# A change to a kernel

A Trainium2 kernel in Tile. Each change is traced through the code before it is run; then its result is given, and at the end why.

## The reference

~~~python
import jax, jax.numpy as jnp
from jax import lax
import numpy as np
D_MODEL = 1024
BATCH = 1
SEQ = 1024
DEPTH = 2
SB_HEADS = 8
SB_HEAD_DIM = 64
SB_WIDTH = SB_HEADS * SB_HEAD_DIM
MLA_HEADS = 8
MLA_NOPE_DIM = 64
MLA_ROPE_DIM = 32
MLA_V_DIM = 64
MLA_QK_DIM = MLA_NOPE_DIM + MLA_ROPE_DIM
MLA_Q_RANK = 384
MLA_KV_RANK = 256
MLA_WIDTH = MLA_HEADS * MLA_V_DIM
D_FF = 4 * D_MODEL
BLOCK_Q = 128
ROPE_THETA = 10000.0
NORM_EPS = 1e-6
N_MOD = 6
IN_WIDTHS = (SB_WIDTH, SB_WIDTH, SB_WIDTH, MLA_Q_RANK, MLA_KV_RANK, MLA_ROPE_DIM, D_MODEL, D_MODEL)
IN_DIM = sum(IN_WIDTHS)
kernel_name = "hybrid_stickbreaking_mla_sqrelu_adaln"
def _rms_norm(x, g):
    xf = x.astype(jnp.float32)
    y = xf * lax.rsqrt(jnp.mean(xf * xf, axis=-1, keepdims=True) + NORM_EPS)
    return y.astype(x.dtype) * g
def _split_cols(p, widths):
    outs, start = [], 0
    for w in widths:
        outs.append(p[..., start:start + w])
        start += w
    return outs
def _rope_tables(positions):
    inv_freq = 1.0 / (ROPE_THETA ** (jnp.arange(0, MLA_ROPE_DIM, 2, dtype=jnp.float32) / MLA_ROPE_DIM))
    ang = positions.astype(jnp.float32)[..., None] * inv_freq
    return jnp.cos(ang), jnp.sin(ang)
def _apply_rope(t, cos, sin):
    half = t.shape[-1] // 2
    t1, t2 = t[..., :half], t[..., half:]
    cs = cos[:, :, None, :].astype(t.dtype)
    sn = sin[:, :, None, :].astype(t.dtype)
    return jnp.concatenate([t1 * cs - t2 * sn, t2 * cs + t1 * sn], axis=-1)
def _stick_breaking_weights(z, mask):
    log_fail = jnp.where(mask, jax.nn.log_sigmoid(-z), 0.0)
    later = lax.cumsum(log_fail, axis=3, reverse=True) - log_fail
    return jnp.where(mask, jnp.exp(jax.nn.log_sigmoid(z) + later), 0.0)
def _softmax_weights(z, mask):
    return jax.nn.softmax(jnp.where(mask, z, -jnp.inf), axis=-1)
def _causal_block_attention(q, k, v, weight_fn, strict):
    seq = q.shape[1]
    scale = q.shape[-1] ** -0.5
    outs = []
    for t0 in range(0, seq, BLOCK_Q):
        end = t0 + BLOCK_Q
        z = jnp.einsum('bqhd,bkhd->bhqk', q[:, t0:end].astype(jnp.float32),
                       k[:, :end].astype(jnp.float32)) * scale
        t_idx = t0 + jnp.arange(BLOCK_Q)[:, None]
        s_idx = jnp.arange(end)[None, :]
        mask = (s_idx < t_idx) if strict else (s_idx <= t_idx)
        w = weight_fn(z, mask)
        outs.append(jnp.einsum('bhqk,bkhd->bqhd', w.astype(v.dtype), v[:, :end]))
    return jnp.concatenate(outs, axis=1)
def setup_inputs(seed: int = 0) -> dict:
    key = jax.random.key(seed)
    ks = jax.random.split(key, 20)
    def nrm(k, shape, fan_in):
        return jax.random.normal(k, shape, jnp.float32) * (fan_in ** -0.5)
    def gain(k, shape):
        return 1.0 + 0.05 * jax.random.normal(k, shape, jnp.float32)
    x = jax.random.normal(ks[0], (BATCH, SEQ, D_MODEL), jnp.float32)
    c = jax.random.normal(ks[1], (BATCH, D_MODEL), jnp.float32)
    offsets = jax.random.randint(ks[2], (BATCH, 1), 0, 1024, dtype=jnp.int32)
    positions = (offsets + jnp.arange(SEQ, dtype=jnp.int32)[None, :]).astype(jnp.int32)
    return {
        "x": x,
        "c": c,
        "positions": positions,
        "w_ada": nrm(ks[3], (DEPTH, D_MODEL, N_MOD * D_MODEL), D_MODEL),
        "b_ada": 0.02 * jax.random.normal(ks[4], (DEPTH, N_MOD * D_MODEL), jnp.float32),
        "g_mix_norm": gain(ks[5], (DEPTH, D_MODEL)),
        "w_in": nrm(ks[6], (DEPTH, D_MODEL, IN_DIM), D_MODEL),
        "g_q_lat": gain(ks[7], (DEPTH, MLA_Q_RANK)),
        "w_q_up": nrm(ks[8], (DEPTH, MLA_Q_RANK, MLA_HEADS * MLA_QK_DIM), MLA_Q_RANK),
        "g_kv_lat": gain(ks[9], (DEPTH, MLA_KV_RANK)),
        "w_kv_up": nrm(ks[10], (DEPTH, MLA_KV_RANK, MLA_HEADS * (MLA_NOPE_DIM + MLA_V_DIM)), MLA_KV_RANK),
        "w_sb_out": nrm(ks[11], (DEPTH, SB_WIDTH, D_MODEL), SB_WIDTH),
        "w_mla_out": nrm(ks[12], (DEPTH, MLA_WIDTH, D_MODEL), MLA_WIDTH),
        "w_mix_out": nrm(ks[13], (DEPTH, D_MODEL, D_MODEL), D_MODEL),
        "g_mlp_norm": gain(ks[14], (DEPTH, D_MODEL)),
        "w_up": nrm(ks[15], (DEPTH, D_MODEL, D_FF), D_MODEL),
        "w_down": nrm(ks[16], (DEPTH, D_FF, D_MODEL), D_FF),
        "g_final": gain(ks[17], (D_MODEL,)),
    }
def reference(x, c, positions, w_ada, b_ada, g_mix_norm, w_in, g_q_lat, w_q_up,
              g_kv_lat, w_kv_up, w_sb_out, w_mla_out, w_mix_out, g_mlp_norm,
              w_up, w_down, g_final):
    B, S, _ = x.shape
    cos, sin = _rope_tables(positions)
    c_act = jax.nn.silu(c)
    for l in range(DEPTH):
        mod = (c_act @ w_ada[l] + b_ada[l])[:, None, :]
        shift1, scale1, gate1, shift2, scale2, gate2 = jnp.split(mod, N_MOD, axis=-1)
        h = _rms_norm(x, g_mix_norm[l]) * (1.0 + scale1) + shift1
        p = h @ w_in[l]
        q_sb, k_sb, v_sb, q_lat, kv_lat, k_rope, gate_sb, gate_mla = _split_cols(p, IN_WIDTHS)
        o_sb = _causal_block_attention(
            q_sb.reshape(B, S, SB_HEADS, SB_HEAD_DIM),
            k_sb.reshape(B, S, SB_HEADS, SB_HEAD_DIM),
            v_sb.reshape(B, S, SB_HEADS, SB_HEAD_DIM),
            _stick_breaking_weights, strict=True)
        o_sb = o_sb.reshape(B, S, SB_WIDTH) @ w_sb_out[l]
        q = (_rms_norm(q_lat, g_q_lat[l]) @ w_q_up[l]).reshape(B, S, MLA_HEADS, MLA_QK_DIM)
        kv = (_rms_norm(kv_lat, g_kv_lat[l]) @ w_kv_up[l]).reshape(
            B, S, MLA_HEADS, MLA_NOPE_DIM + MLA_V_DIM)
        k_nope, v_mla = kv[..., :MLA_NOPE_DIM], kv[..., MLA_NOPE_DIM:]
        q_full = jnp.concatenate(
            [q[..., :MLA_NOPE_DIM], _apply_rope(q[..., MLA_NOPE_DIM:], cos, sin)], axis=-1)
        k_pe = _apply_rope(k_rope[:, :, None, :], cos, sin)
        k_full = jnp.concatenate(
            [k_nope, jnp.broadcast_to(k_pe, (B, S, MLA_HEADS, MLA_ROPE_DIM))], axis=-1)
        o_mla = _causal_block_attention(q_full, k_full, v_mla, _softmax_weights, strict=False)
        o_mla = o_mla.reshape(B, S, MLA_WIDTH) @ w_mla_out[l]
        merged = jax.nn.sigmoid(gate_sb) * o_sb + jax.nn.sigmoid(gate_mla) * o_mla
        x = x + gate1 * (merged @ w_mix_out[l])
        h = _rms_norm(x, g_mlp_norm[l]) * (1.0 + scale2) + shift2
        x = x + gate2 * (jnp.square(jax.nn.relu(h @ w_up[l])) @ w_down[l])
    return _rms_norm(x, g_final)
_drawn_inputs = setup_inputs
def setup_inputs(seed=0):
    import zlib
    import numpy as np
    out = dict(_drawn_inputs(seed))
    spreads = {}
    factors = {'g_q_lat': 8.0, 'g_kv_lat': 5.706}
    for name, (base, spread) in spreads.items():
        noise = np.random.default_rng([zlib.crc32(name.encode()), seed]).standard_normal(out[name].shape)
        drawn = base * np.exp(spread * noise) if base else spread * noise
        out[name] = __import__('jax').numpy.asarray(drawn.astype(out[name].dtype))
    for name, factor in factors.items():
        out[name] = (out[name] * factor).astype(out[name].dtype)
    return out
~~~

## The kernel

This version passes the check below. Parts that the changes do not touch are left out, as marked.

~~~python
import heapq
from contextlib import ExitStack
import numpy as np
import concourse.bass as bass
import concourse.tile as tile
from concourse import mybir
from concourse._compat import with_exitstack
F32 = mybir.dt.float32
F32R = mybir.dt.float32r
BF16 = mybir.dt.bfloat16
I32 = mybir.dt.int32
AF = mybir.ActivationFunctionType
# ... lines 13 to 16 left out
P = 128
S = 1024
D = 1024
KT = D // P
HALF = 512
DEPTH = 2
H = 8
HD = 64
QK_DIM = 96
QR = 384
KVR = 256
DFF = 4096
EPS = 1e-6
NEG = -1e30
# ... lines 31 to 36 stand in the diff
    return view.rearrange("(k p) c -> p k c", p=P)
class View:
    def __init__(self, tile, chain=(), dims=None, box=None):
        self.tile, self.chain = tile, chain
        if box is None:
            dims = [(i, 0, n) for i, n in enumerate(tile.shape)]
# ... lines 43 to 48 left out
    def __getitem__(self, key):
        chain = self.chain + (("__getitem__", (key,), {}),)
# ... lines 51 to 54 left out
        for i, (d, a, b) in enumerate(self.dims):
# ... lines 56 to 59 left out
            if k.step is None or k.step > 0:
                lo, hi, step = k.indices(b - a)
# ... lines 62 to 69 left out
    def rearrange(self, *a, **k):
        return self._then("rearrange", *a, **k)
# ... lines 72 to 82 left out
        self.cls, self.shape, self.dtype, self.name = cls, list(shape), dtype, name
# ... lines 84 to 91 left out
    def rearrange(self, *a, **k):
        return View(self).rearrange(*a, **k)
# ... lines 94 to 99 left out
        self.plan, self.name, self.slots, self.make = plan, name, list(slots), make
        self.tiles, self.next = [], 0
# ... lines 102 to 125 left out
        self.ops, self.tiles = [], []
# ... lines 127 to 130 left out
    def tile(self, cls, shape, dtype, name):
        t = PTile(cls, shape, dtype, name)
        self.tiles.append(t)
        return t
# ... lines 135 to 152 left out
        op.succs, op.news, op.tiles = [], [], []
# ... lines 154 to 358 left out
def width(v):
# ... lines 360 to 367 left out
def cost(eng, method, a, k, outs, ins):
# ... lines 369 to 372 left out
            n *= y - x
        return n * 4 / 360e3
    n = width(outs[0])
# ... lines 376 to 385 stand in the diff
        if isinstance(k.get("bias"), View):
            x += 0.093
        if k.get("accum_out") is not None:
            x += 0.093
        return x + n / 1200.0
    if eng == "DVE":
        if method == "reduce_max":
            n = width(ins[0])
        x = 0.069 + n / 960.0
        if method == "scalar_tensor_tensor" and len(ins) > 2:
            x += 0.06
        if method in ("tensor_scalar", "tensor_copy") and not psum:
            x = 0.069 + n / 1920.0 + (0.06 if len(ins) > 1 else 0)
# ... lines 399 to 404 stand in the diff
        self.halves = halves
    def __getitem__(self, key):
        return self.halves[key[1].start // HALF]
class Trunk:
    def __init__(self, ctx, tc, I, out):
        self.I, self.out = I, out
        self.nc = self.plan = Plan(tc.nc)
        e = ctx.enter_context
        sb = e(tc.tile_pool(name="sb", bufs=1))
        ps = e(tc.tile_pool(name="ps", bufs=1, space=PSUM))
        dr = e(tc.tile_pool(name="dr", bufs=1, space=DRAM))
        self.uid = 0
        self.mod = {}
        def maker(pool):
            return lambda t: pool.tile(t.shape, t.dtype, tag=t.slot or t.name, name=t.name)
        self.make_sb = maker(sb)
        self.const_cls = Cls(self.plan, "const", [], self.make_sb)
        self.dram_cls = Cls(self.plan, "dram", [], maker(dr))
        slots = [f"s{i}" for i in range(46)]
        self.hs, self.ws, self.V = slots[:16], slots[16:22], slots[22:]
        self.T = self.cls("T", [f"t{i}" for i in range(6)])
# ... lines 426 to 440 left out
    def cls(self, name, slots):
        return Cls(self.plan, name, slots, self.make_sb)
    def weight_slots(self, *more):
        self.W = {"raw": self.cls("raw", self.ws[:2]), "parts": self.cls("parts", self.ws[2:] + [*more])}
    def vcls(self, name, *idx):
        return self.cls(name, [self.V[i] for i in idx])
    def tile(self, cls, shape, dtype=F32):
        self.uid += 1
        return self.plan.tile(cls, list(shape), dtype, f"{cls.name}_{self.uid}")
    def const(self, shape, dtype=F32):
        return self.tile(self.const_cls, shape, dtype)
    def full(self, cls, dtype=F32):
        return self.tile(cls, [P, S], dtype)
    def tmp(self, dtype=F32):
        return self.tile(self.T, [P, HALF], dtype)
    def bank(self, tag, shape=(P, HALF)):
        return self.tile(self.B[tag], shape)
    def dt(self, shape):
        return self.tile(self.dram_cls, shape)
# ... lines 460 to 470 left out
        self.mask_c, self.mask_s = self.const([P, P], BF16), self.const([P, P], BF16)
# ... lines 472 to 479 left out
        nc, I = self.nc, self.I
# ... lines 481 to 483 left out
        ps = self.bank("mods")[:, :KT]
# ... lines 485 to 487 left out
        nc.scalar.copy(out=c, in_=ps)
# ... lines 489 to 494 left out
        nc, I = self.nc, self.I
# ... lines 496 to 503 left out
        ps = self.bank(bank)
# ... lines 505 to 512 left out
        nc, I = self.nc, self.I
# ... lines 514 to 517 left out
        for sl in HALVES:
# ... lines 519 to 552 left out
        src = ps[:, : 2 * nb : 2]
# ... lines 554 to 562 left out
        nc, I = self.nc, self.I
        if l not in self.mod:
            self.mod[l] = self.const([P, 48])
        def finish(m, c0, acc):
            hi, lo = (self.tile(self.A, [P, 256], F32R) for _ in range(2))
            nc.scalar.copy(out=hi, in_=acc)
            nc.gpsimd.tensor_sub(lo, acc, bc(hi))
            yield
            ps = self.bank("tp")
            for j in range(2):
                for i, t in enumerate((hi, lo)):
                    nc.tensor.matmul(
                        ps[:, 2 * j : 2 * j + 2], t[:, j * P : (j + 1) * P], self.ones[:, :2], start=i == 0, stop=i == 1
                    )
                    yield
            self.mod_sums(l, m * 8 + c0 // P, ps, 2)
            if c0 + 256 == D:
                self.mod_finish(l, m)
        before = iter(())
# ... lines 582 to 595 left out
        for _ in before:
# ... lines 597 to 601 left out
        nc, I = self.nc, self.I
# ... lines 603 to 683 left out
    def square_sum(self, acc, src, first, eng=None):
# ... lines 685 to 693 left out
        hi, lo = tmp(F32R), tmp(F32R)
        nc.scalar.copy(out=hi, in_=acc)
        nc.vector.tensor_sub(lo, acc, bc(hi))
        ps = self.bank("tp")
        nc.tensor.matmul(ps, self.ones, hi, start=True, stop=False)
        nc.tensor.matmul(ps, self.ones, lo, start=False, stop=True)
# ... lines 700 to 713 left out
        self.H = self.cls("H", self.hs)
        h = [[self.tile(self.H, [P, 2, HALF], F32R) for k in range(KT)] for _ in HALVES]
        self.hh, self.hl = ([Part([h[hf][k][:, i] for hf in range(2)]) for k in range(KT)] for i in range(2))
# ... lines 717 to 728 left out
        hi = self.hh[k][:, sl]
# ... lines 730 to 733 left out
    def norm_blocks(self, acc, xT, l, o, hf, cf, cb):
        nc = self.nc
        R = self.rstd(acc, D, self.tmp)
        mod, sl = self.mod[l], HALVES[hf]
        fs, hs = [], []
# ... lines 739 to 751 left out
    def split_block(self, f, cls):
        hi, lo = (self.tile(cls, [P, 2, HALF], F32R) for _ in range(2))
        self.nc.scalar.copy(out=hi, in_=f)
        self.nc.vector.tensor_sub(lo, f, bc(hi))
        return hi, lo
    def load_w(self, pieces, kt, width=P):
        raw = self.tile(self.W["raw"], [P, kt, width])
        for view, c0, c1 in pieces:
            self.nc.sync.dma_start(out=raw[:, :, c0:c1], in_=view)
        return self.split_w(raw, kt, width)
    def split_w(self, raw, kt, width=P):
        nc = self.nc
        hi, lo = (self.tile(self.W["parts"], [P, kt, width], F32R) for _ in range(2))
        nc.scalar.copy(out=hi, in_=raw)
# ... lines 766 to 773 left out
    def mm3(self, ps, w, xh, xl, sl, kt):
        for k in range(kt):
            self.mm3_k(ps, w, xh, xl, sl, k, kt)
    def product(self, a, b):
        ps = self.bank("pp")
# ... lines 779 to 789 stand in the diff
                for load, evac, m in jobs:
                    w = load()
                    ps = self.bank("pp")
                    self.mm3(ps[:m], w, xh, xl, sl, kt)
                    evac(ps, sl)
                    yield
        else:
            for load, evac, m in jobs:
                w = load()
                for sl in HALVES:
                    ps = self.bank("pp")
                    self.mm3(ps[:m], w, xh, xl, sl, kt)
                    evac(ps, sl)
                    yield
    def make_v(self, vd):
        nc = self.nc
        vT = self.full(self.c_vT)
        nc.sync.dma_start(out=vT, in_=vd)
        V = []
        for g in range(2):
            v = self.tile(self.c_V, [P, 4, 4, HD], F32R)
            ps = self.bank("tp", (P, 4, 2, HD))
# ... lines 812 to 818 left out
            hi, lo = v[:, :, 0:4:3, :], v[:, :, 1:3, :]
# ... lines 820 to 825 left out
        ps = self.bank("sc", (P, S))
# ... lines 827 to 851 left out
    def new_wt(self, Q):
        WT = []
        for g in range((2 * Q + 2 + 3) // 4):
            WT.append([self.tile(c, [P, 4, 256], F32R) for c in (self.c_wth, self.c_wtl)])
# ... lines 856 to 873 left out
        nc.scalar.copy(out=o[mine], in_=acc[other])
        nc.vector.tensor_add(o[mine], acc[mine], o[mine])
        nc.sync.dma_start(out=od[mine, Q * 256 : (Q + 1) * 256], in_=o[mine])
    def sb_weights(self, ps, j):
        nc = self.nc
        n = (j + 1) * P
        F, W = self.full(self.c_F), self.full(self.c_W)
# ... lines 881 to 884 left out
        nc.gpsimd.tensor_mul(W[:, : n - 1], W[:, : n - 1], F[:, 1:n])
        return W
    def mla_weights(self, ps, j):
        nc = self.nc
        n = (j + 1) * P
        scale = QK_DIM ** -0.5
        W = self.full(self.c_W)
        st = self.tile(self.ST, [P, 4])
        nc.vector.reduce_max(out=st[:, 0:1], in_=ps[:, :n], axis=AX)
        nc.vector.tensor_scalar(out=st[:, 1:2], in0=st[:, 0:1], scalar1=-scale, scalar2=None, op0=ALU.mult)
        nc.scalar.activation(
# ... lines 896 to 902 stand in the diff
        Ws, WTs = {}, {}
        passes = {}
        V = None
        LAG = 2
        for i in range(len(units) + LAG + 1):
            if i < len(units):
# ... lines 909 to 911 left out
                ps = self.scores(j, passes[h], mask)
                Ws[i] = weights(ps, j)
            if i == 0:
                V = v()
            if LAG <= i < len(units) + LAG:
# ... lines 917 to 919 left out
                self.transposes(Ws.pop(i - LAG), j, WTs[(h, j // 2)])
            if i >= LAG + 1:
                h, j = units[i - LAG - 1]
# ... lines 923 to 932 stand in the diff
        def evac(ps, sl):
            hi, lo = (tmp or self.tmp)(F32R), (tmp or self.tmp)(F32R)
            self.nc.scalar.copy(out=hi, in_=ps)
            self.nc.vector.tensor_sub(lo, ps, bc(hi))
            self.nc.sync.dma_start(out=d[0, :, sl], in_=bc(hi))
            self.nc.sync.dma_start(out=d[1, :, sl], in_=bc(lo))
        return evac
    def two(self):
        return self.dt([2, P, S])
    def layer(self, l, xT, ssq, before):
        nc, I = self.nc, self.I
        win = lambda c0, n=P: cols(I["w_in"][l, :, c0 : c0 + n])
        win_w = lambda c0: lambda: self.load_w([(win(c0), 0, P)], KT)
        self.new_h()
        hh, hl = self.hh, self.hl
        qd, kd, vd, md, gd, od = {}, {}, {}, {}, {}, {}
        def qkv(p):
            qd[p], kd[p], vd[p] = self.two(), self.two(), self.dt([P, S])
            return [
                (win_w(p * P), self.keep_split(qd[p]), P),
                (win_w(512 + p * P), self.keep_split(kd[p]), P),
                (win_w(1024 + p * P), self.keep(vd[p]), P),
# ... lines 955 to 961 stand in the diff
        ltmp = lambda dtype=F32: self.tile(c_lt, [P, HALF], dtype)
        def lat_evac(m):
            b, first = (0, m == 0) if m < 3 else (1, m == 3)
            def evac(ps, sl):
                t = raw[m][:, sl]
                nc.scalar.copy(out=t, in_=ps)
                i = b, sl.start // HALF
                if first:
                    acc[i] = ltmp()
                    nc.scalar.activation(out=acc[i], in_=t, func=AF.Square)
                else:
                    sq = ltmp()
                    nc.scalar.activation(out=sq, in_=t, func=AF.Square)
                    nc.vector.tensor_add(acc[i], acc[i], sq)
            return evac
        def rope(ps, sl, n, out):
# ... lines 978 to 982 left out
            hi, lo = ltmp(F32R), ltmp(F32R)
            nc.scalar.copy(out=hi, in_=a)
            nc.vector.tensor_sub(lo, a, bc(hi))
            for i, t in enumerate((hi, lo)):
                for r in (0, 64) if n < 64 else (0,):
                    m = n if n < 64 else P
                    o = r // 64 * n
                    nc.sync.dma_start(out=out[i, o : o + m, sl], in_=bc(t[r : r + m]))
        kr = 2176
        def kr_w():
            raw = self.tile(self.W["raw"], [P, KT, P])
            nc.gpsimd.memset(raw, 0.0)
            for i in range(2):
                nc.sync.dma_start(out=raw[:, :, 64 * i : 64 * i + 16], in_=win(kr + 16 * i, 16))
            return self.split_w(raw, KT)
        def lat_norm(b, tiles, width, g):
            for hf, sl in enumerate(HALVES):
                R = self.rstd(acc[b, hf], width, ltmp)
                for i in tiles:
                    t = raw[i][:, sl]
                    nc.vector.scalar_tensor_tensor(
                        out=t, in0=t, scalar=self.v(l, g, 1, i - tiles[0]), in1=R, op0=ALU.mult, op1=ALU.mult
                    )
                    nc.scalar.copy(out=lath[i][:, sl], in_=t)
                    nc.vector.tensor_sub(latl[i][:, sl], t, bc(lath[i][:, sl]))
        jobs = [(win_w(1536 + m * P), lat_evac(m), P) for m in range(5)]
        if l == 0:
            xT, ws, banks = self.start(jobs[:4])
        else:
            self.norm_half(ssq[0], xT, l, 0, HALVES[0])
            for _ in before:
                pass
            self.norm_half(ssq[1], xT, l, 0, HALVES[1])
        c_raw, c_lh, c_cs = self.vcls("lraw", *range(18, 23)), self.vcls("lh", *range(8, 13)), self.vcls("cs", 13, 14)
        raw = [self.full(c_raw) for i in range(5)]
        lath = [self.full(c_lh, F32R) for i in range(5)]
        c_ll = self.vcls("ll", *range(5))
        latl = [self.full(c_ll, F32R) for i in range(5)]
        c_lt = self.vcls("lt", 15, 16, 17, 23, *range(5, 8), *range(18, 23))
        x_d = [self.dt([P, S]) for k in range(KT)]
        for k in range(KT):
            nc.sync.dma_start(out=x_d[k], in_=xT[k])
        if l == 0:
            for (_, evac, _), ps in zip(jobs, banks):
                evac(ps, HALVES[0])
            for (_, evac, _), w in zip(jobs, ws):
                ps = self.bank("pp")
                self.mm3(ps, w, hh, hl, HALVES[1], KT)
                evac(ps, HALVES[1])
        self.weight_slots()
        if l > 0:
            for _ in self.linear(jobs[:4], hh, hl, KT, halves_first=True):
                pass
        for _ in self.linear(jobs[4:], hh, hl, KT):
            pass
        if l == 0:
            self.rope_tables(ltmp)
        cos, sin = self.full(c_cs), self.full(c_cs)
        nc.sync.dma_start(out=cos, in_=self.cos_d)
        nc.sync.dma_start(out=sin, in_=self.sin_d)
# ... lines 1043 to 1050 stand in the diff
            raw = self.tile(self.W["raw"], [P, kt, P])
            for c0, c1, o in pieces:
                for k in range(kt):
                    dst = raw[:, k, o : o + nh * (c1 - c0)].rearrange("p (h c) -> p h c", h=nh)
                    nc.sync.dma_start(out=dst, in_=src[:, k, h0 : h0 + nh, c0:c1])
            return self.split_w(raw, kt)
        for p in range(4):
            mq[p], mk[p], mv[p] = self.two(), self.two(), self.dt([P, S])
# ... lines 1059 to 1061 left out
            for _ in self.linear([(q_w, self.keep_split(mq[p], ltmp), P)], lath, latl, 3):
                pass
            kv_jobs = [(k_w, self.keep_split(mk[p], ltmp), P), (v_w, self.keep(mv[p]), P)]
            for _ in self.linear(kv_jobs, lath[3:], latl[3:], 2):
                pass
            if p % 2 == 0:
                g = p // 2
                qr_d[g] = self.two()
                w = heads_w(wq, 3, 4 * g, 4, [(64, 80, 0), (80, 96, 64)])
                for sl in HALVES:
# ... lines 1072 to 1079 stand in the diff
                r = slice(e * HD, (e + 1) * HD)
                q, k1, k2 = (self.full(self.c_q, F32R) for _ in range(3))
                nc.sync.dma_start(out=bc(q), in_=qd[p][:, r])
                for i, dst in enumerate((k1, k2)):
                    nc.sync.dma_start(out=bc(dst), in_=kd[p][i : i + 1, r].broadcast_to([2, HD, S]))
                return [(q, k1), (q, k2)]
            return load
        def mla_head(p, e):
            def load():
# ... lines 1089 to 1092 left out
                for i in range(2):
                    q, k = (self.tile(self.c_q, [QK_DIM, S], F32R) for _ in range(2))
                    nc.sync.dma_start(out=bc(q[0:HD]), in_=mq[p][i, r])
                    nc.sync.dma_start(out=bc(q[HD : HD + 16]), in_=qr_d[h // 4][i, rr[0]])
                    nc.sync.dma_start(out=bc(q[HD + 16 : QK_DIM]), in_=qr_d[h // 4][i, rr[1]])
                    nc.sync.dma_start(out=bc(k[0:HD]), in_=mk[p][i, r])
                    nc.sync.dma_start(out=bc(k[HD:QK_DIM]), in_=kpe_d[i])
                    out += [q, k]
                qh, kh, ql, kl = out
                return [(qh, kh), (qh, kl), (ql, kh)]
            return load
        self.c_V, self.c_vT = self.vcls("V", 21, 22, 23, 7), self.vcls("vT", 5)
# ... lines 1105 to 1119 stand in the diff
            else:
                self.c_q = self.vcls("mq", *q_slots)
# ... lines 1122 to 1128 stand in the diff
        xT = self.new_x()
        c_m = self.vcls("merged", *range(8, 24))
        mh, ml = [], []
# ... lines 1132 to 1166 stand in the diff
            g = self.mod[l][:, go + m : go + m + 1]
            def evac(ps, sl):
                x = xT[m][:, sl]
                nc.vector.scalar_tensor_tensor(out=x, in0=ps, scalar=g, in1=x, op0=ALU.mult, op1=ALU.add)
                if ssq is not None:
                    self.square_sum(ssq[sl.start // HALF], x, m == 0)
            return evac
        ssq = [self.tmp(), self.tmp()]
        mix_w = lambda m: lambda: self.load_w([(cols(I["w_mix_out"][l, :, m * P : (m + 1) * P]), 0, P)], KT)
        steps = self.linear([(mix_w(m), update(m, 16, ssq), P) for m in range(KT)], mh, ml, KT, halves_first=True)
        for _ in range(KT):
            next(steps)
        V, hs = self.V, self.hs
        c_f, c_b1 = self.cls("hf", hs[:8]), self.cls("b1", hs[8:])
        c_b12, c_b22 = self.cls("b12", V[8:12]), self.cls("b22", V[12:16])
        c_t13, c_t24 = self.cls("t13", V[16:]), self.cls("t24", V[:8])
        f0, h0 = self.norm_blocks(ssq[0], xT, l, 24, 0, c_f, (c_b1, c_b1))
        for _ in steps:
            pass
        f1, h1 = self.norm_blocks(ssq[1], xT, l, 24, 1, c_f, (c_b12, c_b22))
# ... lines 1187 to 1200 stand in the diff
        def hidden(f):
            where = (0, 7) if f % 2 == 0 else (1, 2)
            def evac(ps, sl):
                r = self.tmp()
                nc.scalar.activation(out=r, in_=ps, func=AF.Relu)
                nc.vector.tensor_mul(r, r, r)
                nc.sync.dma_start(out=hid[f // 2][:, where[sl.start // HALF]], in_=r)
            return evac
        def combine(m, u, v):
            ua, ub, va, vb = u[:, :HALF], u[:, HALF:], v[:, :HALF], v[:, HALF:]
            nc.vector.tensor_sub(vb, vb, ub)
            nc.vector.tensor_sub(ub, ub, ua)
            nc.vector.tensor_add(ua, vb, ua)
            nc.vector.tensor_sub(va, va, ua)
            for i, t in ((3, u), (5, v)):
                nc.sync.dma_start(out=hid[m][:, i : i + 2], in_=t.rearrange("p (a b) -> p a b", a=2))
        up_w = lambda f: lambda: self.load_w([(cols(I["w_up"][l, :, f * P : (f + 1) * P]), 0, P)], KT)
        for _ in self.linear([(up_w(f), hidden(f), P) for f in range(4)], xh, xl, KT, halves_first=True):
# ... lines 1219 to 1259 stand in the diff
            next(steps)
            next(ada, None)
        for _ in ada:
            pass
        return self.xT, ssq, steps
    def down(self, l, hid, x_d, ssq):
        nc = self.nc
        xT = self.xT = self.new_x()
        c_w, c_b, c_s = self.cls("wr", self.hs), self.cls("bo", self.V[8:]), self.cls("ws", self.ws)
        N = 8
# ... lines 1270 to 1299 left out
        for n, (c, i) in enumerate(order):
            now, B = B, operand(*order[n + 1]) if n + 1 < len(order) else None
            for p in range(4):
# ... lines 1303 to 1312 left out
                hi, lo = (self.tile(c_s, [P, N, P], F32R) for _ in range(2))
# ... lines 1314 to 1332 left out
    def pair_weights(self, w, c_raw, cls):
        nc = self.nc
        r = []
        for i in range(2):
            t = self.tile(c_raw, [P, 4, 256])
            nc.sync.dma_start(out=t, in_=cols(w[i * HALF : (i + 1) * HALF]))
            r.append(t)
        a11, a21, a12, a22 = (t[:, :, i * P : (i + 1) * P] for t in r for i in range(2))
        s1, s2, s3, s4 = (self.tile(self.T, [P, 4, P]) for _ in range(4))
        nc.vector.tensor_add(s1, a21, a22)
        nc.vector.tensor_sub(s2, s1, a11)
        nc.vector.tensor_sub(s3, a11, a21)
        nc.vector.tensor_sub(s4, a12, s2)
        out = []
        for pair in ((a11, s2), (s3, s1), (a22, a12), (s4,)):
            if len(pair) == 2:
                his, los = (self.tile(cls, [P, 2, 4, P], F32R) for _ in range(2))
                parts = [(his[:, i], los[:, i]) for i in range(2)]
            else:
                t = self.tile(cls, [P, 2, 4, P], F32R)
                parts = [(t[:, 0], t[:, 1])]
            for src, (hi, lo) in zip(pair, parts):
                nc.scalar.copy(out=hi, in_=src)
                nc.gpsimd.tensor_sub(lo, src, bc(hi))
                out.append((hi, lo))
        a11, s2, s3, s1, a22, a12, s4 = out
        return a11, s3, a12, a22, s1, s2, s4
    @staticmethod
    def chain(gens):
        for g in gens:
            yield from g
    @staticmethod
    def interleave(a, na, b, nb, c):
        done = 0
        for i, _ in enumerate(a):
            if i % 2 == 1:
                next(c, None)
            want = (i + 1) * nb // na
            while done < want:
                next(b, None)
                done += 1
    def final(self, xT, before):
        nc = self.nc
        self.attention_banks()
        self.H = self.cls("H", self.hs)
        gB = self.full(self.H)
        nc.sync.dma_start(out=gB, in_=self.I["g_final"].rearrange("(o d) -> o d", o=1).broadcast_to([P, D]))
        for t in range(8):
            if t == 4:
                for _ in before:
# ... lines 1383 to 1389 left out
            st = self.tile(self.ST, [P, 4])
# ... lines 1391 to 1416 left out
def kernel(**inputs):
# ... lines 1418 to 1420 left out
    arrays, I = {}, {}
    for name in _INS + ["rope_const"]:
        a = rope_const() if name == "rope_const" else np.ascontiguousarray(inputs[name])
        arrays[f"in_{name}"] = a
        I[name] = nc.dram_tensor(f"in_{name}", a.shape, mybir.dt.from_np(a.dtype), kind="ExternalInput").ap()
# ... lines 1426 to 1430 left out
~~~

## The check

Each version is built for the chip and then run in the instruction-level simulator with its race detector on. The run must end, and the outputs must be finite and agree with the reference within bounds. A version can fail by a data race, a semaphore race, a deadlock, NaN or inf, wrong values, a read of memory that it has not written, or a refusal by the build. The simulator fills memory that was never written with NaN and refuses most reads of bytes that still belong to an earlier tile. Tile gives a tile its slot at its first write; tiles of one tag take their slots in the order in which the code first writes them, while other ready work may be reordered; a deadlock over slots is found when the kernel is built. The race detector takes semaphore waits and drains, with what follows from them, as order. Queue order serves between TensorE's matmuls and transposes, except in the row-tile case below; on another engine it does not order a compute instruction's write after an earlier compute instruction's read, whatever the distance. It also counts as data races, when nothing orders them, two engines on one PSUM bank and 32-partition quadrant, reads included; two matmuls from different row tiles of one tiling mode into one bank and quadrant; and two Pool instructions in which different Q7 cores both read or both write the same 16 partitions, the cores being counted from each operand's start partition. A wait on an engine's compute instruction covers its earlier compute instructions. Most reads of SBUF or PSUM bytes last written under another tensor's name are refused, padding included.

## Change 1, to the kernel above

~~~diff
--- before.py
+++ after.py
@@ -31,6 +31,14 @@
 TWO_PI = 6.283185307179586
 MAGIC = 12582912.0
 HALVES = (slice(0, HALF), slice(HALF, S))
+SB_STEPS = (4, 4, 4, 4)
+MLA_STEPS = (4, 3, 3, 3)
+GATES = 12
+MID = 4
+CHAIN = 5
+LOOP = 2
+LATE = 3
+ON_ACT = (0, 2, 4, 6)
 def bc(ap):
     return ap.bitcast(F32)
 def cols(view):
@@ -376,10 +384,10 @@
     if eng == "PE":
         dt = str(ins[0].tile.dtype)
         if "32r" in dt:
-            return (n if n >= 256 else 4 * n) / 2400.0 + 0.0005
+            return 0.107 if n < 16 else (n if n >= 256 else 4 * n) / 2400.0 + 0.003
         if "bfloat" in dt:
-            return n / 2400.0
-        return 0.107 if method == "transpose" else 0.06
+            return n / 2400.0 + 0.003
+        return 0.109 if method == "transpose" else 0.13
     psum = any(getattr(v.tile.cls, "psum", False) for v in ins)
     if eng == "ACT":
         x = 0.052 if psum else 0.093
@@ -399,6 +407,8 @@
         return x
     if method == "memset":
         return 0.036 + n / 1200.0
+    if method == "tensor_scalar":
+        return 0.26 + n * 3.33e-3
     return 0.15 + n * 2.1e-3
 class Part:
     def __init__(self, halves):
@@ -779,11 +789,46 @@
         mm = self.nc.tensor.matmul
         for k in range(4):
             ah, al = a[0][:, k, :], a[1][:, k, :]
-            bh, bl = (t[:, k % 2] for t in b[k // 2])
+            bh, bl = b[k]
             mm(ps, ah, bh, start=k == 0, stop=False)
             mm(ps, ah, bl, start=False, stop=False)
             mm(ps, al, bh, start=False, stop=k == 3)
         return ps
+    def right_operands(self, f0, f1, c13, c24):
+        T = {}
+        for out, a, b, dst, cls in ((1, 2, 0, 0, c13), (3, 3, 2, 2, c13), (2, 3, 0, 3, c24), (4, 3, 1, 1, c24)):
+            T[out] = []
+            for j in range(2):
+                t = [f0[j], f0[2 + j], f1[j], f1[2 + j]]
+                self.nc.vector.tensor_sub(t[dst], t[a], t[b])
+                hi, lo = self.split_block(t[dst], cls)
+                T[out] += [(hi[:, i], lo[:, i]) for i in range(2)]
+        return T
+    def strassen(self, jobs, B11, B21, B22, T, c_raw, c_parts, c_u, ada):
+        nc = self.nc
+        for w, finish in jobs:
+            a, S3, c, d, S1, S2, S4 = self.pair_weights(w, c_raw, c_parts)
+            u, v = self.full(c_u), self.full(c_u)
+            next(ada, None)
+            p1 = self.product(a, B11)
+            nc.scalar.copy(out=u[:, :HALF], in_=p1)
+            p6 = self.product(S2, T[2])
+            nc.vector.tensor_add(u[:, HALF:], p6, u[:, :HALF])
+            next(ada, None)
+            p7 = self.product(S3, T[3])
+            nc.vector.tensor_add(v[:, :HALF], p7, u[:, HALF:])
+            p5 = self.product(S1, T[1])
+            nc.vector.tensor_add(v[:, HALF:], p5, v[:, :HALF])
+            nc.vector.tensor_add(u[:, HALF:], p5, u[:, HALF:])
+            next(ada, None)
+            p4 = self.product(d, T[4])
+            nc.vector.tensor_sub(v[:, :HALF], v[:, :HALF], p4)
+            p2 = self.product(c, B21)
+            nc.vector.tensor_add(u[:, :HALF], p2, u[:, :HALF])
+            next(ada, None)
+            p3 = self.product(S4, B22)
+            nc.vector.tensor_add(u[:, HALF:], p3, u[:, HALF:])
+            finish(u, v)
     def linear(self, jobs, xh, xl, kt, halves_first=False):
         if halves_first:
             for sl in HALVES:
@@ -896,7 +941,10 @@
             out=W[:, :n], in_=ps[:, :n], func=AF.Exp, bias=st[:, 1:2], scale=scale, accum_out=st[:, 2:3]
         )
         nc.vector.reciprocal(out=st[:, 3:4], in_=st[:, 2:3])
-        nc.vector.tensor_scalar(out=W[:, :n], in0=W[:, :n], scalar1=st[:, 3:4], scalar2=None, op0=ALU.mult)
+        if j in ON_ACT:
+            nc.scalar.activation(out=W[:, :n], in_=W[:, :n], func=AF.Copy, scale=st[:, 3:4])
+        else:
+            nc.vector.tensor_scalar(out=W[:, :n], in0=W[:, :n], scalar1=st[:, 3:4], scalar2=None, op0=ALU.mult)
         return W
     def attend(self, heads, v, weights, mask, od):
         units = [(h, j) for h in range(2) for j in range(8)]
@@ -923,10 +971,10 @@
                 if j % 2 == 1:
                     self.av(V, h, j // 2, WTs.pop((h, j // 2)), od)
             yield
-    def keep(self, dst):
+    def keep(self, dst, func=AF.Copy):
         def evac(ps, sl):
             g = self.tmp()
-            self.nc.scalar.copy(out=g, in_=ps)
+            self.nc.scalar.activation(out=g, in_=ps, func=func)
             self.nc.sync.dma_start(out=dst[:, sl], in_=g)
         return evac
     def keep_split(self, d, tmp=None):
@@ -955,7 +1003,7 @@
             ]
         def gate(m):
             gd[m] = self.dt([P, S])
-            return (win_w(2208 + m * P), self.keep(gd[m]), P)
+            return (win_w(2208 + m * P), self.keep(gd[m], AF.Sigmoid), P)
         kpe_d = self.dt([2, 32, S])
         qr_d, mq, mk, mv = {}, {}, {}, {}
         acc = {}
@@ -1043,8 +1091,12 @@
         lat_norm(0, range(0, 3), QR, "g_q_lat")
         lat_norm(1, range(3, 5), KVR, "g_kv_lat")
         kr_job = (kr_w, lambda ps, sl: rope(ps, sl, 16, kpe_d), P)
-        for _ in self.linear([kr_job] + qkv(0) + [gate(m) for m in range(4)], hh, hl, KT):
+        rest = [gate(m) for m in range(GATES, 16)]
+        mid = qkv(0) + rest[:MID] + qkv(1)
+        rest = rest[MID:]
+        for _ in self.linear([kr_job] + mid[:CHAIN], hh, hl, KT):
             pass
+        mid = mid[CHAIN:]
         wq = I["w_q_up"][l].rearrange("(k p) (h c) -> p k h c", p=P, c=QK_DIM)
         wkv = I["w_kv_up"][l].rearrange("(k p) (h c) -> p k h c", p=P, c=P)
         def heads_w(src, kt, h0, nh, pieces):
@@ -1072,8 +1124,41 @@
                     ps = self.bank("pp")
                     self.mm3(ps, w, lath, latl, sl, 3)
                     rope(ps, sl, 64, qr_d[g])
-            for _ in self.linear([gate(4 + p)], hh, hl, KT):
-                pass
+            if p < LOOP:
+                for _ in self.linear([mid.pop(0)], hh, hl, KT):
+                    pass
+        for _ in self.linear(mid[:-LATE], hh, hl, KT):
+            pass
+        c_f = self.vcls("hf", *range(8, 16))
+        fs = []
+        for sl in HALVES:
+            fs.append([])
+            for b in range(4):
+                f = self.tile(c_f, [P, 2, HALF])
+                for i in range(2):
+                    nc.vector.tensor_add(f[:, i], bc(hh[2 * b + i][:, sl]), bc(hl[2 * b + i][:, sl]))
+                fs[-1].append(f)
+        T = self.right_operands(*fs, self.vcls("t13", *range(16, 24)), self.vcls("t24", *range(8)))
+        for _ in self.linear(mid[-LATE:], hh, hl, KT):
+            pass
+        def gates(m):
+            gd[m], gd[m + 1] = self.dt([P, S]), self.dt([P, S])
+            def finish(*uv):
+                for i, t in enumerate(uv):
+                    nc.scalar.activation(out=t, in_=t, func=AF.Sigmoid)
+                    nc.sync.dma_start(out=gd[m + i], in_=t)
+            return finish
+        B11, B21, B22 = (
+            [(hh[k][:, sl], hl[k][:, sl]) for k in ks]
+            for ks, sl in ((range(4), HALVES[0]), (range(4, 8), HALVES[0]), (range(4, 8), HALVES[1]))
+        )
+        g0 = 2208
+        pairs = [(I["w_in"][l, :, g0 + m * P : g0 + (m + 2) * P], gates(m)) for m in range(0, GATES, 2)]
+        slots = self.ws + self.V[8:16]
+        self.strassen(
+            pairs, B11, B21, B22, T, self.cls("pr", slots[:2]), self.cls("pw", slots[2:11]), self.cls("u", slots[11:]), iter(())
+        )
+        self.weight_slots()
         self.attention_banks()
         def sb_head(p, e):
             def load():
@@ -1105,15 +1190,38 @@
         self.c_W = self.vcls("W", 6, 13, 14)
         self.c_wth, self.c_wtl = self.vcls("wth", 0, 2, 4, 16), self.vcls("wtl", 1, 3, 15, 17)
         q_slots = [*range(8, 13), 18, 19, 20]
-        fill = []
-        for p in range(3):
-            fill += [self.linear(qkv(p + 1), hh, hl, KT)]
-        fill += [self.linear([gate(m)], hh, hl, KT) for m in range(8, 16)]
+        def outputs(b):
+            his, los = [], []
+            for p in range(4):
+                hi, lo = self.full(self.H, F32R), self.full(self.H, F32R)
+                for sl in HALVES:
+                    t = self.tmp()
+                    nc.sync.dma_start(out=t, in_=od[b, p][:, sl])
+                    nc.scalar.copy(out=hi[:, sl], in_=t)
+                    nc.vector.tensor_sub(lo[:, sl], t, bc(hi[:, sl]))
+                his.append(hi)
+                los.append(lo)
+            return his, los
+        def out_w(src, m):
+            return lambda: self.load_w([(cols(src[l, :, m * P : (m + 1) * P]), 0, P)], 4)
+        def sb_out():
+            def evac(m):
+                sd[m] = self.dt([P, S])
+                def f(ps, sl):
+                    g = self.tmp()
+                    nc.sync.dma_start(out=g, in_=gd[m][:, sl])
+                    nc.vector.tensor_mul(g, ps, g)
+                    nc.sync.dma_start(out=sd[m][:, sl], in_=g)
+                return f
+            oh, ol = outputs("sb")
+            yield from self.linear([(out_w(I["w_sb_out"], m), evac(m), P) for m in range(KT)], oh, ol, 4)
+        sd = {}
+        fill = [self.linear(qkv(2) + qkv(3) + rest, hh, hl, KT), sb_out()]
         fill = self.chain(fill)
         ada = self.modulation(0, [2, 3, 4, 5]) if l == 0 else iter(())
-        for name, head, weights, mask, vals in (
-            ("sb", sb_head, self.sb_weights, self.mask_s, vd),
-            ("mla", mla_head, self.mla_weights, self.mask_c, mv),
+        for name, head, weights, mask, vals, steps in (
+            ("sb", sb_head, self.sb_weights, self.mask_s, vd, SB_STEPS),
+            ("mla", mla_head, self.mla_weights, self.mask_c, mv, MLA_STEPS),
         ):
             if name == "sb":
                 self.c_q, self.c_F = self.vcls("sq", *q_slots[:6]), self.vcls("F", *q_slots[6:])
@@ -1122,7 +1230,7 @@
             for p in range(4):
                 od[name, p] = self.dt([P, S])
                 a = self.attend([head(p, e) for e in range(2)], lambda: self.make_v(vals[p]), weights, mask, od[name, p])
-                self.interleave(a, 19, fill, 6 if name == "sb" else 3, ada)
+                self.interleave(a, 19, fill, steps[p], ada)
         for _ in self.chain([fill, ada]):
             pass
         self.wide_banks()
@@ -1132,35 +1240,19 @@
         for k in range(KT):
             mh.append(self.full(c_m, F32R))
             ml.append(self.full(c_m, F32R))
-        oh, ol = {}, {}
-        for b in ("sb", "mla"):
-            oh[b], ol[b] = [], []
-            for p in range(4):
-                h_, l_ = self.full(self.H, F32R), self.full(self.H, F32R)
-                for sl in HALVES:
-                    t = self.tmp()
-                    nc.sync.dma_start(out=t, in_=od[b, p][:, sl])
-                    nc.scalar.copy(out=h_[:, sl], in_=t)
-                    nc.vector.tensor_sub(l_[:, sl], t, bc(h_[:, sl]))
-                oh[b].append(h_)
-                ol[b].append(l_)
-        for m in range(KT):
-            ws = []
-            for b, src in (("sb", I["w_sb_out"]), ("mla", I["w_mla_out"])):
-                ws.append((b, self.load_w([(cols(src[l, :, m * P : (m + 1) * P]), 0, P)], 4)))
-            for sl in HALVES:
-                t = []
-                for i, (b, w) in enumerate(ws):
-                    g = self.tmp()
-                    nc.sync.dma_start(out=g, in_=gd[m + 8 * i][:, sl])
-                    nc.scalar.activation(out=g, in_=g, func=AF.Sigmoid)
-                    ps = self.bank("pp")
-                    self.mm3(ps, w, oh[b], ol[b], sl, 4)
-                    nc.vector.tensor_mul(g, ps, g)
-                    t.append(g)
-                nc.vector.tensor_add(t[0], t[0], t[1])
-                nc.scalar.copy(out=mh[m][:, sl], in_=t[0])
-                nc.vector.tensor_sub(ml[m][:, sl], t[0], bc(mh[m][:, sl]))
+        def merge(m):
+            def evac(ps, sl):
+                g, t = self.tmp(), self.tmp()
+                nc.sync.dma_start(out=g, in_=gd[m + 8][:, sl])
+                nc.sync.dma_start(out=t, in_=sd[m][:, sl])
+                nc.vector.tensor_mul(g, ps, g)
+                nc.vector.tensor_add(t, g, t)
+                nc.scalar.copy(out=mh[m][:, sl], in_=t)
+                nc.vector.tensor_sub(ml[m][:, sl], t, bc(mh[m][:, sl]))
+            return evac
+        oh, ol = outputs("mla")
+        for _ in self.linear([(out_w(I["w_mla_out"], m), merge(m), P) for m in range(KT)], oh, ol, 4):
+            pass
         for k in range(KT):
             nc.sync.dma_start(out=xT[k], in_=x_d[k])
         def update(m, go, ssq):
@@ -1187,14 +1279,8 @@
         for k in range(KT):
             nc.sync.dma_start(out=x_d[k], in_=xT[k])
         xh, xl = ([Part([h[k // 2][i][:, k % 2] for h in (h0, h1)]) for k in range(KT)] for i in range(2))
-        T = {}
-        for out, a, b, dst, cls in ((1, 2, 0, 0, c_t13), (3, 3, 2, 2, c_t13), (2, 3, 0, 3, c_t24), (4, 3, 1, 1, c_t24)):
-            T[out] = []
-            for j in range(2):
-                t = [f0[j], f0[2 + j], f1[j], f1[2 + j]]
-                nc.vector.tensor_sub(t[dst], t[a], t[b])
-                T[out].append(self.split_block(t[dst], cls))
-        B11, B21, B22 = h0[:2], h0[2:], h1[2:]
+        T = self.right_operands(f0, f1, c_t13, c_t24)
+        B11, B21, B22 = ([(t[0][:, i], t[1][:, i]) for t in h for i in range(2)] for h in (h0[:2], h0[2:], h1[2:]))
         NP = DFF // P // 2
         hid = [self.dt([P, 8, HALF]) for m in range(NP)]
         ada = self.modulation(l + 1, range(6)) if l + 1 < DEPTH else iter(())
@@ -1219,41 +1305,24 @@
             pass
         wslots = self.ws + hs[:8] + V[8:12]
         c_pr, c_pw, c_u = self.cls("pr", wslots[:2]), self.cls("pw", wslots[2:14]), self.cls("u", wslots[14:])
-        for m in range(2, DFF // P // 2):
-            a, S3, c, d, S1, S2, S4 = self.pair_weights(I["w_up"][l, :, 2 * m * P : 2 * (m + 1) * P], c_pr, c_pw)
-            u, v = self.full(c_u), self.full(c_u)
-            next(ada, None)
-            p1 = self.product(a, B11)
-            nc.scalar.copy(out=u[:, :HALF], in_=p1)
-            p6 = self.product(S2, T[2])
-            nc.vector.tensor_add(u[:, HALF:], p6, u[:, :HALF])
-            next(ada, None)
-            p7 = self.product(S3, T[3])
-            nc.vector.tensor_add(v[:, :HALF], p7, u[:, HALF:])
-            p5 = self.product(S1, T[1])
-            nc.vector.tensor_add(v[:, HALF:], p5, v[:, :HALF])
-            nc.vector.tensor_add(u[:, HALF:], p5, u[:, HALF:])
-            next(ada, None)
-            p4 = self.product(d, T[4])
-            nc.vector.tensor_sub(v[:, :HALF], v[:, :HALF], p4)
-            p2 = self.product(c, B21)
-            nc.vector.tensor_add(u[:, :HALF], p2, u[:, :HALF])
-            next(ada, None)
-            p3 = self.product(S4, B22)
-            nc.vector.tensor_add(u[:, HALF:], p3, u[:, HALF:])
-            for t in (v, u):
-                nc.scalar.activation(out=t, in_=t, func=AF.Relu)
-                nc.scalar.activation(out=t, in_=t, func=AF.Square)
-            nc.sync.dma_start(out=hid[m][:, 0], in_=u[:, :HALF])
-            nc.sync.dma_start(out=hid[m][:, 1:3], in_=v.rearrange("p (a b) -> p a b", a=2))
-            combine(m, u, v)
-            if m in (3, 5):
-                u, v = self.full(c_u), self.full(c_u)
-                i = m // 2 - 1
-                nc.sync.dma_start(out=u[:, :HALF], in_=hid[i][:, 0])
-                nc.sync.dma_start(out=u[:, HALF:], in_=hid[i][:, 7])
-                nc.sync.dma_start(out=v.rearrange("p (a b) -> p a b", a=2), in_=hid[i][:, 1:3])
-                combine(i, u, v)
+        def store(m):
+            def finish(u, v):
+                for t in (v, u):
+                    nc.scalar.activation(out=t, in_=t, func=AF.Relu)
+                    nc.scalar.activation(out=t, in_=t, func=AF.Square)
+                nc.sync.dma_start(out=hid[m][:, 0], in_=u[:, :HALF])
+                nc.sync.dma_start(out=hid[m][:, 1:3], in_=v.rearrange("p (a b) -> p a b", a=2))
+                combine(m, u, v)
+                if m in (3, 5):
+                    u, v = self.full(c_u), self.full(c_u)
+                    i = m // 2 - 1
+                    nc.sync.dma_start(out=u[:, :HALF], in_=hid[i][:, 0])
+                    nc.sync.dma_start(out=u[:, HALF:], in_=hid[i][:, 7])
+                    nc.sync.dma_start(out=v.rearrange("p (a b) -> p a b", a=2), in_=hid[i][:, 1:3])
+                    combine(i, u, v)
+            return finish
+        pairs = [(I["w_up"][l, :, 2 * m * P : 2 * (m + 1) * P], store(m)) for m in range(2, NP)]
+        self.strassen(pairs, B11, B21, B22, T, c_pr, c_pw, c_u, ada)
         ssq = [self.tmp(), self.tmp()]
         steps = self.down(l, hid, x_d, ssq)
         for _ in range(48):
~~~

### Trace

1. Hunks in order.
 - Constants: SB_STEPS (4,4,4,4), MLA_STEPS (4,3,3,3), GATES 12, MID 4, CHAIN 5, LOOP 2, LATE 3, ON_ACT.
 - `cost`: new timing numbers for PE and Pool, no buffer touched.
 - `product` takes flat `b[k]`; `right_operands` and `strassen` are factored out, on bank `pp` and caller-given classes.
 - `mla_weights`: for j in 0, 2, 4, 6 the normalisation of W moves to ACT.
 - `keep` takes `func`; gates are stored after Sigmoid.
 - `layer`: gates 12..15 stay in `linear`, and qkv(0) and qkv(1) come early. New `hf`, `t13`, `t24` tiles on V slots. Gates 0..11 go through `strassen` with `pr`, `pw`, `u`.
 - Attention: new `outputs` and `sb_out`, a new `fill`, and `steps[p]` in `interleave`.
 - Merge: the `sb` half is read back from `sd`; only the `mla` product remains.
 - MLP: the same Strassen through the helpers.

2. `cost` alters only estimates, so it can alter the order of otherwise ready work. The ordering lines of Plan are left out; no operand depends on this hunk.

3. `product`. Before, `bh, bl = (t[:, k % 2] for t in b[k // 2])`. Now `T[out] += [(hi[:, i], lo[:, i]) for i in range(2)]` gives four entries: k=0 is j=0, i=0, and k=3 is j=1, i=1. B11 in the MLP is flattened the same way. In `layer`, `hh[k][:, sl]` on a Part returns the half tile's view, k=0..3 for B11 and 4..7 for B21 and B22. Shapes are [128,512] on both sides. The operands agree.

4. Slot counts of the new Strassen stage. `fs` makes 2 × 4 = 8 tiles on V[8..15]. T[1] and T[3] each make 2 × 2 = 4 tiles, 8 on V[16..23]; T[2] and T[4] make 8 on V[0..7]. `slots` holds 6 + 8 = 14 names: `pr` 2, `pw` 9, `u` 3. One pair needs 2 raw, 7 parts (three pairs of two, plus one) and 2 of `u`. Could `pw` on V[8..] overwrite an `f` still needed? After `right_operands` nothing reads `fs`, as B11, B21 and B22 come from `hh` and `hl`. The classes suffice for one pair.

5. Does the order of in-place subtractions survive? The tuple is (1: 2−0 into 0), (3: 3−2 into 2), (2: 3−0 into 3), (4: 3−1 into 1), the same as the removed loop. At the third, f[0] already holds T1, as it did before. Values are unchanged.

6. Gate bookkeeping. `rest` = gates 12, 13, 14, 15. `mid` = q0, k0, v0, g12, g13, g14, g15, q1, k1, v1, ten jobs. `rest = rest[4:]` is empty. CHAIN takes five (through g13). LOOP pops g14 at p=0 and g15 at p=1. `mid[:-3]` is empty and `mid[-3:]` is q1, k1, v1. Strassen fills gd[0..11] by pairs m = 0, 2, .., 10. All sixteen gates are written, each after Sigmoid, and the merge no longer applies Sigmoid. This closes.

7. ACT normalisation: `nc.scalar.activation(out=W[:, :n], in_=W[:, :n], func=AF.Copy, scale=st[:, 3:4])`. A per-partition scale is legal on ACT, since the Trainium skill says ScalarE takes scale as an immediate or a [128,1] pointer. The reciprocal on DVE writes st[:, 3:4] first, and Tile orders that dependency. Nothing fails here on the printed lines.

8. The new fill: `fill = [self.linear(qkv(2) + qkv(3) + rest, hh, hl, KT), sb_out()]`. `rest` is empty, so the first generator has 3 + 3 = 6 jobs. `linear` without `halves_first` yields once per half, so 12 yields. `sb_out` is a generator: its `oh, ol = outputs("sb")` runs at the first `next` that passes the twelfth yield.

9. When does that `next` occur? `attend` loops 16 + 2 + 1 = 19 times with one `yield` each, matching `interleave(a, 19, fill, steps[p], ada)`. Inside, `want = (i + 1) * nb // na` with nb = 4 reaches 1 at i=4 (20//19), 2 at i=9 (40//19), 3 at i=14 (60//19) and 4 at i=18 (76//19). Each sb pair therefore takes four steps.
 - p=0: steps 1..4, within qkv(2).
 - p=1: steps 5..8; qkv(2) is complete at step 6, before p=2 needs it.
 - p=2: steps 9..12; qkv(3) is complete at step 12, at i=18.
 - p=3: step 13 at i=4 leaves `linear` and enters `sb_out`.

10. What has been written into od["sb", 3] at that point? Its tile is made just before `attend` by `od[name, p] = self.dt([P, S])`, so the lookup succeeds. Writes come from `av`: `nc.sync.dma_start(out=od[mine, Q * 256 : (Q + 1) * 256], in_=o[mine])`, called for `units[i - LAG - 1]` with j odd. At i=4 the unit is units[1] = (h=0, j=1), so Q=0 only. The columns past 256, and every column of head 1 (units 8..15), have no recorded write. Head 1's first `av` is unit 9 at i=12 and its last is unit 15 at i=18.

11. What does `outputs("sb")` read? For p in range(4), including 3, `nc.sync.dma_start(out=t, in_=od[b, p][:, sl])` over both halves, all 128 partitions. For p=3 the second half, columns 512..1023, has no earlier write at all. It runs entirely within step 13, before its first product.

12. Could a scheduler move that read after the later `av` writes? The read stands earlier in program order, so against those writes it is write-after-read, and the dependency would hold the writers back, not the reader. The Plan's own lines are left out, but as recorded nothing makes the read follow the writes. od["sb", 3] is a fresh DRAM tile with a unique name from `uid`, so it holds no earlier valid value.

13. Where does it go? The stale half passes through `nc.scalar.copy(out=hi[:, sl], in_=t)` and the subtraction into `ol`, then into every sb product m = 0..7, through `sd` and into the merge. Never-written memory is NaN in the simulator, so the fault meets the check at the read, or as NaN right after.

14. Remaining places. `sb_out` uses self.H tiles (8 of 16 slots) after the last qkv use of `hh`, so that slot reuse closes. Its 16 yields against 4 + 13 remaining steps finish before the merge, so `sd` is complete there. The MLP `store` keeps the old order of Relu, Square, stores and `combine`.

15. Weighing. Steps 8 to 11 give a read of od["sb", 3] fourteen loop trips before its last write, in both layers, on every schedule that respects recorded order. Nothing else found fails. The forecast is a read of DRAM that was never written; NaN on the way is the second possible wording of the same fault.

Verdict before the run: it reads memory that it has not written, or goes out of bounds (chance of passing: 5 in 100).

### Result

The version produced NaN or inf.

~~~text
NonfiniteError: dram_1120_5535 has 49152 nan elements, 75%
~~~

## Trying a fix

Steps 9 to 11 found it. `dram_1120_5535` fits od["sb", 3]: 49152 NaN at 75% means a [128, 512] read whose written part is 64 × 256 = 16384, head 0's Q=0. `sb_out` must start after pair 3's last `av`, with qkv(3) still complete before that pair.

~~~diff
--- before.py
+++ after.py
@@ -32,5 +32,5 @@
 MAGIC = 12582912.0
 HALVES = (slice(0, HALF), slice(HALF, S))
-SB_STEPS = (4, 4, 4, 4)
+SB_STEPS = (4, 4, 4, 0)
 MLA_STEPS = (4, 3, 3, 3)
 GATES = 12
~~~

Twelve steps finish both qkv jobs before pair 3. With zero steps there, `outputs("sb")` first runs in the first MLA pair, after every stick-breaking `av`. MLA takes 13 of the 16 yields, and the drain loop takes the last 3 before `wide_banks` and the merge. The remaining risk is a hidden fault in the MLA phase or later: slot reuse beside the MLA heads, the ACT normalisation or the merge. None shows on the printed lines, so passing is likely. Chance of passing: 88 in 100.

The patched version passed the check.

The run confirms that starting `sb_out` in the first MLA pair clears the NaN; the patched version was not run on a chip. It cures the fault. It gives up the fill beside the last stick-breaking pair, and 3 of the 16 `sb_out` yields now drain after attention. Tying the 64 written rows to head 0 guesses at the left-out lines that set `mine`. The run tested all hunks together, so none is proven alone.

## Why change 1 failed

Recorded order decides what a read sees, and the check states that memory never written is NaN. A load of `od` must therefore be recorded after every `av` that writes bytes which it reads. Before the change, `od` was loaded after both attention loops, which ensured this for both branches. A chip would be harmed: `o_sb` would be built from bytes that are not the head outputs.

The trace in hindsight. The cause was right; the run reported it as the NaN that step 15 ranked second, behind an unwritten read named as such. Steps 9 to 11 decided it and hold. Step 11 stressed the second half of the tile, but the 75% fits the first half, which is loaded earlier. Step 12 rested on left-out lines of Plan; the failing result settles its doubt, since the read was not moved behind the later writes. The patched version changes one constant and leaves the `strassen`, gate and ON_ACT work of steps 3 to 7 as it was. That work passed together with the rest.

To carry over. When work is moved into a generator that fills another loop, count its yields against the loop's steps and check that the step entering each consumer comes after the recorded writes of all the bytes that it loads.
